# A change to a kernel

A Trainium2 kernel in raw Bass. Each change is traced through the code before it is run; then its result is given, and at the end why.

## The inputs

From the reference program:

~~~python
D_MODEL = 1024
BATCH = 1
SEQ = 256
DEPTH = 2
F32 = jnp.float32
RMS_EPS = 1e-6
NEG = -1e30
N_ATTN_HEADS = 8
ATTN_HEAD_DIM = 64
ATTN_WIDTH = N_ATTN_HEADS * ATTN_HEAD_DIM
REL_BUCKETS = 32
REL_MAX_DIST = 1024
SSD_HEADS = 24
SSD_HEAD_DIM = 64
SSD_INNER = SSD_HEADS * SSD_HEAD_DIM
SSD_GROUPS = 4
SSD_STATE = 128
SSD_CONV = 4
SSD_CHUNK = 128
SSD_XBC = SSD_INNER + 2 * SSD_GROUPS * SSD_STATE
SWA_KV_HEADS = 2
SWA_WINDOW = 128
SWA_BLOCK = 128
GDN_HEADS = 12
GDN_HEAD_DIM = 128
GDN_INNER = GDN_HEADS * GDN_HEAD_DIM
GDN_CONV = 4
GDN_CHUNK = 64
MOBA_BLOCK = 256
MOBA_TOPK = 3
MOBA_QBLOCK = 128
FFN_DIM = 2816
FFN_CONV = 3
MIX_WIDTH = SSD_INNER + ATTN_WIDTH
AB_SIZES = (SSD_INNER, SSD_XBC, SSD_HEADS, ATTN_WIDTH, SWA_KV_HEADS * ATTN_HEAD_DIM, SWA_KV_HEADS * ATTN_HEAD_DIM)
AB_COLS = sum(AB_SIZES)
AB_SPLITS = tuple(int(v) for v in np.cumsum(AB_SIZES)[:-1])
CD_COLS = sum(CD_SIZES)
CD_SPLITS = tuple(int(v) for v in np.cumsum(CD_SIZES)[:-1])
~~~

The reference program's inputs, by name, type and shape:

~~~text
x: float32 [1, 256, 1024]
c: float32 [1, 1024]
rel_bias: float32 [32, 8]
norm_w: float32 [2, 4, 1024]
ada_w: float32 [2, 1024, 6144]
ada_b: float32 [2, 6144]
ab_w_in: float32 [1, 1024, 4888]
ab_w_out: float32 [1, 2048, 1024]
ssd_conv_w: float32 [1, 4, 2560]
ssd_conv_b: float32 [1, 2560]
ssd_dt_bias: float32 [1, 24]
ssd_a_log: float32 [1, 24]
ssd_d: float32 [1, 24]
ssd_norm_w: float32 [1, 1536]
swa_sinks: float32 [1, 8]
cd_w_in: float32 [1, 1024, 7704]
cd_w_out: float32 [1, 2048, 1024]
gdn_conv_w: float32 [1, 4, 4608]
gdn_dt_bias: float32 [1, 12]
gdn_a_log: float32 [1, 12]
gdn_norm_w: float32 [1, 128]
ffn_w_up: float32 [2, 1024, 5632]
ffn_conv_w: float32 [2, 3, 5632]
ffn_conv_b: float32 [2, 5632]
ffn_w_down: float32 [2, 2816, 1024]
~~~

## The kernel

This version passes the check below. Parts that the changes do not touch are left out, as marked.

~~~python
from contextlib import ExitStack
import numpy as np
import concourse.bass as bass
from concourse import mybir
F32 = mybir.dt.float32
F32R = mybir.dt.float32r
ACT = mybir.ActivationFunctionType
ALU = mybir.AluOpType
AX = mybir.AxisListType
ds = bass.ds
P = 128
D_MODEL, SEQ = 1024, 256
DT = D_MODEL // P
NB = SEQ // P
AH, AD = 8, 64
SSD_H, SSD_P, SSD_G = 24, 64, 4
HPG = SSD_H // SSD_G
GH, GD, GC = 12, 128, 64
FT = 2816 // P
NEG = -1e30
EPS_COL = 1e-6
XBC_T, ZT, GQ_T, MIX_T = 20, 12, 36, 16
def layout():
    parts, n = {}, 0
    for name, count in (("dt0", 1), ("conv0", XBC_T), ("q0", 4), ("k0", 1), ("v0", 1), ("z0", ZT), ("out0", MIX_T),
                        ("up0", 2 * FT), ("down0", FT), ("dt1", 1), ("conv1", GQ_T), ("q1", 4), ("k1", 4), ("v1", 4),
                        ("z1", ZT), ("out1", MIX_T), ("up1", 2 * FT), ("down1", FT)):
# ... lines 28 to 30 left out
PARTS, UNITS = layout()
ADA_UNITS = 2 * 6 * DT
ADA_WITH = {"q0": 16, "k0": 20, "out0": 40, "down0": 52, "q1": 72, "k1": 76, "out1": 80, "down1": 92}
# ... lines 34 to 41 left out
PRM_G = -(-PRM_COLS // P)
# ... lines 43 to 45 left out
CST, CST_COLS = {}, 0
# ... lines 47 to 49 left out
    CST[_name] = CST_COLS
# ... lines 51 to 83 left out
def build(nc, w_dram, ada_dram, x_dram, prm_dram, row_dram, cst_dram, bucket_dram, rel_dram, scratch, out_dram):
    with ExitStack() as ctx:
        sem = lambda name: ctx.enter_context(nc.semaphore(name))
        cursor = [-(-nc.sbuf_base // 32) * 32]
        def sb(name, shape, dt=F32, at=None):
            size = int(np.prod(shape[1:])) * 4
            off = cursor[0] if at is None else at
            t = nc.alloc_sbuf_tensor_at(name, [P] + list(shape[1:]), dt, offset=off)
            if at is None:
                cursor[0] += -(-size // 32) * 32
            return t
        def region(size):
            at = -(-cursor[0] // 32) * 32
# ... lines 97 to 103 stand in the diff
        w_hi = sb("w_hi", [P, 4, 4, P], F32R)
        w_lo = sb("w_lo", [P, 4, 4, P], F32R)
        cst = sb("cst", [P, CST_COLS])
        prm = sb("prm", [P, PRM_G * P])
        rows = sb("rows", [P, ROW_COLS])
        mods = sb("mods", [P, 2, 6, DT])
        gain = sb("gain", [P, 2, 4, DT])
# ... lines 111 to 113 left out
        a_hi = sb("a_hi", [P, 22, SEQ], F32R, at=at_hi)
        a_lo = sb("a_lo", [P, 22, SEQ], F32R, at=at_lo)
        arena = region(78 * KB)
# ... lines 117 to 122 left out
        ada_sum = sb("ada_sum", [P, 2, 2, P], at=extra + 10 * KB)
        assert cursor[0] <= nc.sbuf_usable_end, (cursor[0], nc.sbuf_usable_end)
        conv0 = sb("conv0", [P, XBC_T, SEQ], at=arena)
# ... lines 126 to 133 stand in the diff
        prm_rows = sb("prm_rows", [P, PRM_G, P], at=arena + 20 * KB)
        bucket = sb("bucket", [P, 2, 384], at=arena + 24 * KB)
        rel = sb("rel", [P, 8], at=arena + 20 * KB + PRM_G * 512)
        bias_vec = sb("bias_vec", [P, 2, 384], at=arena + 27 * KB)
# ... lines 138 to 144 left out
        bias = sb("bias", [P, AH, SEQ], at=arena + 48 * KB)
# ... lines 146 to 177 left out
        PB = [ctx.enter_context(nc.psum_tensor(f"proj{i}", [P, 512], F32)) for i in range(4)]
        AB = [ctx.enter_context(nc.psum_tensor(f"acc{i}", [P, 512], F32)) for i in range(4)]
        BANKS = PB + AB
        ada_ps = AB[3]
        def C(name, a=0, n=None, p0=0, p1=P):
            n = n or 128
# ... lines 184 to 189 stand in the diff
        w_landed = [sem(f"w_landed{i}") for i in range(4)]
        ada_landed = [sem(f"ada_landed{i}") for i in range(8)]
        w_rounded, w_split, w_used = sem("w_rounded"), sem("w_split"), sem("w_used")
        ada_terms, ada_added, mods_read = sem("ada_terms"), sem("ada_added"), sem("mods_read")
# ... lines 194 to 202 stand in the diff
        dt_copied, dt_turned, v0_copied, v0_turned = (sem(n) for n in ("dt_copied", "dt_turned", "v0_copied", "v0_turned"))
        up_first, up_taps, gelu_done, prod_done, g_rounded, g_ready = (
            sem(n) for n in ("up_first", "up_taps", "gelu_done", "prod_done", "g_rounded", "g_ready"))
        s_scored, s_biased, s_max, s_exp, s_norm = (sem(n) for n in ("s_scored", "s_biased", "s_max", "s_exp", "s_norm"))
        s_turned, s_copied, s_out, s_rounded, s_ready = (
            sem(n) for n in ("s_turned", "s_copied", "s_out", "s_rounded", "s_ready"))
        gate_abs, gate_exp, gate_ln, gate_ready = (sem(n) for n in ("gate_abs", "gate_exp", "gate_ln", "gate_ready"))
        d_item_mm, d_item, d_cum_mm, d_cum, d_tail, d_xd = (sem(n) for n in ("ssd_item_mm", "ssd_item", "ssd_cum_mm", "ssd_cum", "ssd_tail", "ssd_xd"))
        d_decay_mm, d_diff, d_decay, d_mmat, d_y_mm, d_y = (
            sem(n) for n in ("ssd_decay_mm", "ssd_diff", "ssd_decay", "ssd_mmat", "ssd_y_mm", "ssd_y"))
        d_gated, d_sq, d_sum, d_root, d_inv, d_spread, d_mix, d_rounded, mix_ready = (
# ... lines 214 to 228 left out
        freed = {}
        totals = {}
        for name, (n0, cnt) in PARTS.items():
# ... lines 232 to 243 left out
        banks = {n: BANKS[bank_id(n)] for n in freed}
        before = {n: max((m for m in freed if m < n and bank_id(m) == bank_id(n)), default=None) for n in freed}
        def units(e, name, step):
            cnt = PARTS[name][1]
            for k in range(min(4, cnt)):
                step(k, 0, k)
            span = 8 if name[:-1] == "down" else 4
            groups = 0 if name[:-1] == "out" else max(cnt - 4, 0) // span
            if groups > 0:
                with e.Fori(0, groups) as g:
                    i = g * (span // 4)
                    for j in range(4, 4 + span):
                        step(4 * i + j, i, j)
            for k in range(min(4, cnt) + span * groups, cnt):
                step(k, 0, k)
        def w_half(n, a):
            s = (2 * n + a) % 4
            return w_hi[:, s], w_lo[:, s], raw[:, n % 4, 4 * a:4 * a + 4]
        def ada_slots(m, count=1):
# ... lines 263 to 266 left out
        ada_pair = lambda m: ADA_SUMMED.index(m) // 2
        names = {}
        def S(name, a=0, n=48, p0=0, p1=P):
# ... lines 270 to 275 stand in the diff
            return ap.rearrange("p (a t) -> p a t", a=1)
# ... lines 277 to 291 stand in the diff
            count = {"k0": 0, "down0": 20}.get(name, 4)
            return k >= count if isinstance(k, int) else count <= 4
# ... lines 294 to 298 left out
        def _(sp):
            def load_w(n, i=0):
                if n >= 4:
                    sp.wait_ge(w_split, 8 * i + 2 * n - 6)
# ... lines 303 to 377 left out
                    load_ada(56 + k)
            for k in range(8, 12):
# ... lines 380 to 386 stand in the diff
                load_ada(m)
            stream(n_q1 - 4, n_q1 + 4)
# ... lines 389 to 392 left out
            sp.wait_ge(c_o, 12)
# ... lines 394 to 401 left out
            stream(n_out1 + 15, n_up1 + 4)
# ... lines 403 to 411 stand in the diff
                return pe.matmul(out, a, b, start=start, stop=stop, skip_group_check=True)
            def ada_unit(m, bank, first=False):
                pe.wait_ge(ada_landed[m % 8], 16 * (m // 8 + 1))
# ... lines 415 to 450 stand in the diff
                for b in range(NB):
                    last = mm(bank[:, SEQ + 24 * b:SEQ + 24 * b + 24], dt_rows[:, b * P:b * P + P], C("ident", 0, 24))
                last.then_inc(dt_turned, 1)
            def project(name, some=None, done=0):
                n0 = PARTS[name][0]
                def step(k, i, j):
                    if isinstance(k, int) and k < done:
                        return
                    n = n0 + j
                    if before[n] is not None:
                        s, at, per = freed[before[n]]
                        pe.wait_ge(s, 4 * per * i + at)
                    for a in range(2):
                        pe.wait_ge(w_split, 8 * i + 2 * n + a + 1)
                        hi, lo, _ = w_half(n, a)
                        for q in range(4):
                            t = 4 * a + q
                            for p_, (u, v) in enumerate(((hi, h_hi), (hi, h_lo), (lo, h_hi))):
                                last = mm(banks[n][:, 0:SEQ], u[:, q], v[:, t], t == 0 and p_ == 0, t == 7 and p_ == 2)
# ... lines 470 to 476 stand in the diff
                    for k in some:
                        step(k, 0, k)
            def project_values(some):
                n0, cnt = PARTS["v1"]
                for k in some:
                    if k == 0:
                        for n in (n0, n0 + 1):
                            s, at, _ = freed[before[n]]
                            pe.wait_ge(s, at)
                    for a in range(2):
                        pe.wait_ge(w_split, 2 * (n0 + k) + a + 1)
                        hi, lo, _ = w_half(n0 + k, a)
                        t = 2 * k + a
                        for p_, (u, v) in enumerate(((hi, h_hi), (hi, h_lo), (lo, h_hi))):
                            for b in range(NB):
# ... lines 492 to 516 stand in the diff
                return last
            def spread_rows(out, cols):
# ... lines 519 to 537 stand in the diff
                    last = mm(AB[q][:, :], C("reverse"), hankels[layer][:, 2 * q:2 * q + 2, :])
# ... lines 539 to 801 left out
            pe.wait_ge(in_landed[0], 16)
            pe.wait_ge(in_landed[1], 16)
            for g in range(PRM_G):
                last = pe.transpose(PB[g // 4][:, (g % 4) * P:(g % 4 + 1) * P], prm_rows[:, g, :], C("ident"))
            last.then_inc(prm_turned, 1)
# ... lines 807 to 826 stand in the diff
            project("k0")
# ... lines 828 to 845 stand in the diff
            pe.wait_ge(conv_taps, 3 * (XBC_T + GQ_T))
            for k in range(4):
                project("q1", some=(k,))
# ... lines 849 to 854 left out
                    lengths(9 + 2 * k)
# ... lines 856 to 870 stand in the diff
            def link(ins):
                chain[0] += 1
                ins.then_inc(act_step, 1)
                act.wait_ge(act_step, chain[0])
            def round_half(n, a, i=0):
                if n >= UNITS:
                    return
                if a == 0:
                    act.wait_ge(w_landed[n % 4], 16 * i + 16 * (n // 4 + 1))
                if 2 * n + a >= 4:
                    act.wait_ge(w_used, 8 * i + 2 * n + a - 3)
                hi, _, src = w_half(n, a)
                act.activation(hi, src, ACT.Copy).then_inc(w_rounded, 1)
            def stream(name, before=None, after=None, some=None):
# ... lines 885 to 890 stand in the diff
                        act.nop(nofuse=True)
                        before(k, i, j, banks[n][:, 0:SEQ])
                    round_half(n + 2, 1, i)
                    if after is not None and j:
                        after(k - 1, i, j - 1)
# ... lines 896 to 914 left out
            def up(layer):
                base = 2 * FT * layer
                def first(k, i, j, ps):
# ... lines 918 to 921 left out
                    act.activation((yv if half else yg)[:, s], ps, ACT.Identity, bias=b, scale=w).then_inc(up_first, 1)
                def finish(k, i, j):
# ... lines 924 to 928 left out
                    else:
                        act.wait_ge(prod_done, FT * layer + pair + 1)
                        act.nop(nofuse=True)
                        act.activation(a_hi[:, ds(pair, 1), :], prod[:, s:s + 1], ACT.Copy).then_inc(g_rounded, 1)
# ... lines 933 to 964 stand in the diff
                    stream("v1", some=(0, 1))
                act.wait_ge(s_max, layer + 1)
                for h in range(AH):
                    act.activation(scores[:, h, 0:SEQ], scores[:, h, 0:SEQ], ACT.Exp, bias=S("neg_max", h, 1),
                                   accum_out=S("prob_sum", h, 1)).then_inc(s_exp, 1)
                    act.activation(scores[:, h, SEQ:384], scores[:, h, SEQ:384], ACT.Exp, bias=S("neg_max", 8 + h, 1),
                                   accum_out=S("prob_sum", 8 + h, 1)).then_inc(s_exp, 1)
# ... lines 972 to 1048 left out
            def square(n):
                if n >= 3:
                    act.wait_ge(n_sum, n - 2)
                act.activation(g_sq[:, n % 3], conv1[:, 2 * n:2 * n + 2], ACT.Square).then_inc(n_sq, 1)
# ... lines 1053 to 1114 left out
            def mixer(layer):
# ... lines 1116 to 1128 left out
                else:
# ... lines 1130 to 1133 left out
                    for k in range(8):
# ... lines 1135 to 1141 left out
                        if k == 6:
                            act.wait_ge(n_sum, 12)
                            act.activation(S("l2", 0, 48), PB[2][:, 0:48], ACT.Sqrt, bias=EPS).then_inc(n_root, 1)
# ... lines 1145 to 1150 left out
                stream(f"out{layer}")
            act.wait_ge(prm_ready, 1)
# ... lines 1153 to 1172 stand in the diff
            def link(ins):
                chain[0] += 1
                ins.then_inc(dve_step, 1)
                dve.wait_ge(dve_step, chain[0])
            def fl(ap):
                return ap.rearrange("p a b -> p (a b)")
            def split_half(n, a, i=0):
                if n >= UNITS:
                    return
                hi, lo, src = w_half(n, a)
                dve.wait_ge(w_rounded, 8 * i + 2 * n + a + 1)
                dve.tensor_tensor(lo, src, hi.bitcast(F32), ALU.subtract).then_inc(w_split, 1)
            def ada_term(m, k, i=0):
                p = ada_pair(m)
                dst, w, c_ = ada_sum[:, p % 2], ada_slots(m, 2)[0][:, :, k], c_cols[:, k:k + 1]
                if k == 0:
# ... lines 1189 to 1192 left out
                    dve.tensor_scalar(dst, w, c_, None, ALU.mult).then_inc(ada_terms, 1)
                else:
                    dve.wait_ge(ada_terms, 8 * p + k + 16 * i)
                    dve.scalar_tensor_tensor(dst, w, c_, dst, ALU.mult, ALU.add).then_inc(ada_terms, 1)
            def stream(name, work=None, after=None, some=None):
                n0, cnt = PARTS[name]
# ... lines 1199 to 1204 stand in the diff
                        halves.pop(0)()
                        ada_term(m, t + 1, i)
                        halves.pop(0)()
                        ada_term(m, t + 2, i)
                        ada_term(m, t + 3, i)
                    if work is not None:
# ... lines 1211 to 1216 stand in the diff
                    units(dve, name, step)
# ... lines 1218 to 1271 left out
            def read_mods(a, b, bank):
                dve.wait_ge(ada_added, b)
                m = mods[:, :, :, :].rearrange("p l s k -> p (l s k)")
                dve.tensor_tensor(m[:, a:b], bank[:, a:b], prm[:, PRM["ada_b"] + a:PRM["ada_b"] + b], ALU.add).then_inc(mods_read, 1)
            def make_gain(layer, which, mods_at):
                dve.wait_ge(mods_read, mods_at)
                c = PRM["norm"] + (4 * layer + which) * 8
                w, g = prm[:, c:c + 8], gain[:, layer, which]
                section = {0: 1, 1: 2, 2: 4, 3: 5}[which]
                m = mods[:, layer, section]
                if which % 2 == 0:
# ... lines 1283 to 1324 stand in the diff
                    stream("v1", some=(0, 1))
                dve.wait_ge(bias_ready, layer + 1)
# ... lines 1327 to 1332 left out
                dve.wait_ge(s_biased, 2 * (n8 + AH))
# ... lines 1334 to 1627 left out
            dve.memset(rel[32:33, :], 1.0).then_inc(rel_ones, 1)
            dve.wait_ge(prm_turned, 1)
            dve.tensor_copy(prm[:, 0:512], PB[0][:, :])
            dve.tensor_copy(prm[:, 512:PRM_G * P], PB[1][:, 0:PRM_G * P - 512]).then_inc(prm_ready, 1)
            dve.wait_ge(c_ready, 1)
# ... lines 1633 to 1672 stand in the diff
            pool.wait_ge(s_ready, 8)
# ... lines 1674 to 1677 left out
            for b in range(NB):
                t = conv1[:, 0:GH, b * P:b * P + P]
                pool.tensor_tensor(t, t, egc[:, b * GH:b * GH + GH], ALU.mult).then_inc(g_scaled, 1)
# ... lines 1681 to 1686 left out
def unit_columns(w, first, count, width=P):
# ... lines 1688 to 1693 left out
def kernel(**inputs):
# ... lines 1695 to 1704 left out
        both = np.stack([unit_columns(w, 0, FT), unit_columns(w, FT * P, FT)], axis=2)
# ... lines 1706 to 1713 left out
    prm = np.concatenate([prm, np.zeros((PRM_G * P - PRM_COLS, P), np.float32)]).reshape(PRM_G, P, P).transpose(1, 0, 2)
    rows = np.concatenate([v[k].reshape(1, -1) for k in ("ssd_dt_bias", "ssd_a_log", "ssd_d", "swa_sinks", "gdn_dt_bias",
# ... lines 1716 to 1730 stand in the diff
~~~

## The check

Each version is built for the chip and then run in the instruction-level simulator with its race detector on. The run must end, and the outputs must be finite and agree with the reference within bounds. A version can fail by a data race, a semaphore race, a deadlock, NaN or inf, wrong values, a read of memory that it has not written, or a refusal by the build. The simulator fills memory that was never written with NaN and refuses most reads of bytes that still belong to an earlier tile.

## Change 1, to the kernel above

~~~diff
--- before.py
+++ after.py
@@ -97,7 +97,7 @@
             cursor[0] = at + size
             return at
         KB = 1024
-        x = sb("x", [P, DT, SEQ])
+        x = sb("x", [P, NB, D_MODEL])
         h_hi = sb("h_hi", [P, DT, SEQ], F32R)
         h_lo = sb("h_lo", [P, DT, SEQ], F32R)
         raw = sb("raw", [P, 4, 8, P])
@@ -126,8 +126,12 @@
         conv1 = sb("conv1", [P, GQ_T, SEQ], at=arena)
         convs = (conv0, conv1)
         zs = sb("zs", [P, ZT, SEQ], at=arena + 36 * KB)
-        sq = sb("sq", [P, DT, SEQ], at=arena)
-        yr = sb("yr", [P, DT, SEQ], at=arena + 8 * KB)
+        y_junk = sb("y_junk", [P, NB, 2, 512], at=arena)
+        x_junk = sb("x_junk", [P, NB, D_MODEL], at=arena)
+        yr = sb("yr", [P, DT, SEQ], at=arena)
+        yn = sb("yn", [P, NB, 2, 512], at=arena + 8 * KB)
+        diag = sb("diag", [P, NB, P], at=arena + 22 * KB)
+        g_low, g_high = (sb(f"g_rows{i}", [P, 2, 512], at=arena + at * KB) for i, at in enumerate((16, 60)))
         yg = sb("yg", [P, 2, SEQ], at=arena + 24 * KB)
         yv = sb("yv", [P, 2, SEQ], at=arena + 26 * KB)
         prod = sb("prod", [P, 2, SEQ], at=arena + 28 * KB)
@@ -184,6 +188,7 @@
             return cst[p0:p1, CST[name] + a:CST[name] + a + n]
         EPS = cst[:, CST["eps"]:CST["eps"] + 1]
         acc = lambda k: AB[k // 2][:, (k % 2) * SEQ:(k % 2 + 1) * SEQ]
+        y_bank = lambda a, b: AB[2 * b + a]
         tile_at = lambda k: k if k < 12 else k + 6
         in_landed = [sem(f"in_landed{i}") for i in range(5)]
         bias_vec_stored, hankel_landed, out_stored = sem("bias_vec_stored"), sem("hankel_landed"), sem("out_stored")
@@ -194,9 +199,11 @@
         act_step, dve_step = sem("act_step"), sem("dve_step")
         rel_ones, prm_turned, prm_ready, c_ready = (sem(n) for n in ("rel_ones", "prm_turned", "prm_ready", "c_ready"))
         vec_mm, vec_copied, hankel_mm, bias_ready = (sem(n) for n in ("vec_mm", "vec_copied", "hankel_mm", "bias_ready"))
-        squares, sums, roots, scaled, h_rounded, h_ready, x_ready = (
-            sem(n) for n in ("squares", "sums", "roots", "scaled", "h_rounded", "h_ready", "x_ready"))
-        inv_rms, spread, y_scaled = sem("inv_rms"), sem("spread"), sem("y_scaled")
+        gain_made, g_spread, g_copied = (sem(n) for n in ("gain_made", "g_spread", "g_copied"))
+        y_first, y_sqd, y_part, y_root, y_scaled, x_ready = (
+            sem(n) for n in ("y_first", "y_sqd", "y_part", "y_root", "y_scaled", "x_ready"))
+        x_sq, x_root, x_diag, x_turned, h_plain, h_scaled, h_rounded, h_ready = (
+            sem(n) for n in ("x_sq", "x_root", "x_diag", "x_turned", "h_plain", "h_scaled", "h_rounded", "h_ready"))
         z_silu, zeroed, c_zeroed = sem("z_silu"), sem("zeroed"), sem("c_zeroed")
         dt_read, conv_first, conv_taps, conv_done = (sem(n) for n in ("dt_read", "conv_first", "conv_taps", "conv_done"))
         copied = sem("copied")
@@ -270,6 +277,8 @@
             names.setdefault(name, len(names))
             assert len(names) <= 36
             return small[p0:p1, names[name], a:a + n]
+        NORM_AT = {"y_ms": 0, "y_part": 4, "y_rms": 6, "y_inv": 8, "x_ms": 10, "x_rms": 12, "x_inv": 14, "root_table": 16}
+        M = lambda name, a, n: S("norm", NORM_AT[name] + a, n)
         def bc(ap, *shape):
             return ap.broadcast_to(list(shape))
         def one(ap):
@@ -277,15 +286,18 @@
         last_copy = {q: freed[PARTS[q][0] + PARTS[q][1] - 1][1] for q in ("k0", "v0", "z0", "k1", "v1", "z1")}
         O_BANK = (AB[3], PB[2])
         Y_BANK = (AB[2], AB[3], PB[2])
-        FIRST_AFTER = [PARTS[q][0] % 4 for q in ("dt0", "up0", "up0", "dt1", "dt1", "up1", "up1", "up1")]
-        SUM_BANK = [PB[(f + 2) % 4] for f in FIRST_AFTER]
-        ROW_BANK = [PB[(f + 3) % 4] for f in FIRST_AFTER]
-        ADA_BANK = {"q0": PB[3], "k0": PB[3], "v0": PB[3], "out0": PB[2], "down0": PB[0], "q1": PB[3], "k1": PB[3], "v1": PB[3],
-                    "out1": PB[1], "down1": PB[2]}
-        ADA_AFTER = {("q0", 3): 16, ("k0", 0): 18, ("v0", 0): 20, ("down0", 3): 52, ("down0", 21): 70, ("q1", 3): 72,
-                     ("k1", 1): 74, ("k1", 3): 76, ("v1", 1): 78, ("down1", 3): 92, ("down1", 21): 94}
-        for k in range(5, 17, 2):
-            ADA_AFTER["out0", k], ADA_AFTER["out1", k] = 40 + k - 5, 80 + k - 5
+        POSTS = ("out0", "down0", "out1", "down1")
+        G_BANKS = ((PB[0], PB[1]), (PB[1], PB[3]), (PB[0], PB[3]), (PB[1], PB[3]))
+        G_ROWS = (g_low, g_low, g_high, g_low)
+        ADA_BANK = {"q0": PB[3], "k0": PB[3], "v0": PB[3], "out0": PB[2], "down0": PB[0], "q1": PB[3], "k1": PB[3],
+                    "v1": PB[3], "out1": PB[1], "down1": PB[2]}
+        ADA_AFTER = {("q0", 3): 16, ("k0", 0): 18, ("v0", 0): 20, ("down0", 20): 70, ("q1", 3): 72,
+                     ("k1", 1): 74, ("k1", 3): 76, ("v1", 1): 78, ("down1", 3): 92, ("down1", 4): 94}
+        for k in (5, 7, 9, 11, 13, 14):
+            ADA_AFTER["out0", k], ADA_AFTER["out1", k] = 40 + k // 2 * 2 - 4, 80 + k // 2 * 2 - 4
+        ADA_AFTER["out0", 14], ADA_AFTER["out1", 14] = 50, 90
+        for k in range(3, 20, 2):
+            ADA_AFTER["down0", k] = 52 + k - 3
         def k_tail(name, k):
             if name[:-1] == "out":
                 return not 2 <= k < 14
@@ -380,7 +392,7 @@
                 load_w(n_down0 + 8 + k)
                 load_ada(60 + k)
             stream(n_down0 + 20, n_q1 - 20)
-            sp.wait_ge(x_ready, 2 * DT)
+            sp.wait_ge(x_ready, 4)
             hankel_load(1)
             for m in range(72, 76):
                 stream(n_q1 - 20 + 4 * (m - 72), n_q1 - 16 + 4 * (m - 72))
@@ -403,9 +415,10 @@
             for m in range(92, 96):
                 load_ada(m)
             stream(n_up1 + 4, UNITS)
-            sp.wait_ge(x_ready, 4 * DT)
-            sp.dma_start(out_dram, x[:, :, :]).then_inc(out_stored, 16)
-            sp.wait_ge(out_stored, 16)
+            for b in range(NB):
+                sp.wait_ge(x_ready, 7 + b)
+                sp.dma_start(out_dram[:, b], x[:, b]).then_inc(out_stored, 16)
+            sp.wait_ge(out_stored, 32)
         @block.tensor
         def _(pe):
             def mm(out, a, b, start=True, stop=True):
@@ -415,36 +428,36 @@
                 for k in range(8):
                     last = mm(bank[:, 0:P], ada_slots(m)[0][:, 0, k], c_silu[:, k, C_COL - m:C_COL - m + P], first and k == 0, k == 7)
                 last.then_inc(ada_added, 1)
-            def ada_sums(m, i, bank, first=False):
+            def ada_sums(m, bank, first=False):
                 p = ada_pair(m)
-                pe.wait_ge(ada_terms, 8 * p + 8 + 16 * i)
-                if not isinstance(i, int):
-                    pe.nop(nofuse=True)
+                pe.wait_ge(ada_terms, 8 * p + 8)
                 for q in range(2):
-                    last = mm(bank[:, 0:P], ada_sum[:, p % 2, q], C("pick", P - 1 - m - q) if isinstance(i, int) else
-                              cst[:, ds(CST["pick"] + P - 1 - m - q - 4 * i, P)], first and q == 0, True)
+                    last = mm(bank[:, 0:P], ada_sum[:, p % 2, q], C("pick", P - 1 - m - q), first and q == 0, True)
                 last.then_inc(ada_added, 2)
-            def ada_with(name, k, i, j):
+            def ada_with(name, k):
                 if isinstance(k, int) and (name, k) in ADA_AFTER:
                     m = ADA_AFTER[name, k]
-                    ada_sums(m, 0, ADA_BANK[name], m in (16, 40, 52, 72, 80, 92))
-                elif name in ADA_WITH and not k_tail(name, k) and not isinstance(k, int) and j % 2:
-                    ada_sums(ADA_WITH[name] + j - 3, i, ADA_BANK[name])
+                    ada_sums(m, ADA_BANK[name], m in (16, 40, 52, 72, 80, 92))
             def project_pair(n, norm):
                 for m in (n, n + 1):
                     if before[m] is not None:
                         s, at, _ = freed[before[m]]
                         pe.wait_ge(s, at)
                 for t in range(8):
+                    a, q = t // 4, t % 4
+                    pe.wait_ge(h_rounded, 8 * norm + t + 1)
+                    for m in (n, n + 1):
+                        if q == 0:
+                            pe.wait_ge(w_split, 2 * m + a + 1)
+                        hi, lo, _ = w_half(m, a)
+                        mm(banks[m][:, 0:SEQ], hi[:, q], h_hi[:, t], t == 0, False)
+                        mm(banks[m][:, 0:SEQ], lo[:, q], h_hi[:, t], False, False)
                     pe.wait_ge(h_ready, 8 * norm + t + 1)
                     for m in (n, n + 1):
-                        if t % 4 == 0:
-                            pe.wait_ge(w_split, 2 * m + t // 4 + 1)
-                        hi, lo, _ = w_half(m, t // 4)
-                        for p_, (u, v) in enumerate(((hi, h_hi), (hi, h_lo), (lo, h_hi))):
-                            last = mm(banks[m][:, 0:SEQ], u[:, t % 4], v[:, t], t == 0 and p_ == 0, t == 7 and p_ == 2)
-                            if (m, t, p_) in ((n, 3, 2), (n, 7, 2), (n + 1, 7, 0), (n + 1, 7, 2)):
-                                last.then_inc(w_used, 1)
+                        last = mm(banks[m][:, 0:SEQ], w_half(m, a)[0][:, q], h_lo[:, t], False, t == 7)
+                        if m == n and q == 3:
+                            last.then_inc(w_used, 1)
+                last.then_inc(w_used, 2)
             def turn_dt(layer):
                 bank = banks[PARTS[f"dt{layer}"][0]]
                 pe.wait_ge(dt_copied, layer + 1)
@@ -470,7 +483,7 @@
                         last.then_inc(w_used, 1)
                     if name[:-1] == "conv" and isinstance(k, int) and k == 1:
                         turn_dt(int(name[-1]))
-                    ada_with(name, k, i, j)
+                    ada_with(name, k)
                 if some is None:
                     units(pe, name, step)
                 else:
@@ -492,25 +505,40 @@
                                 last = mm(V_BANK[b][:, :], v[:, t, b * P:b * P + P], u.rearrange("p a b -> p (a b)"),
                                           t == 0 and p_ == 0, t == 7 and p_ == 2)
                         last.then_inc(w_used, 1)
-                    ada_with("v1", k, 0, k)
-            def accumulate(name, ready, first_ready, at):
+                    ada_with("v1", k)
+            def accumulate(post, ready, first_ready, at):
+                name = POSTS[post]
                 n0, cnt = PARTS[name]
-                def step(k, i, j):
-                    n = n0 + j
-                    if ready is not None:
-                        pe.wait_ge(ready, first_ready + k + 1)
+                for k in range(cnt):
+                    n, s = n0 + k, at(k)
+                    pe.wait_ge(ready, first_ready + k + 1)
                     for a in range(2):
-                        pe.wait_ge(w_split, 8 * i + 2 * n + a + 1)
-                        hi, lo, _ = w_half(n, a)
-                        for q in range(4):
-                            t = 4 * a + q
-                            s = at(k)
-                            for p_, (u, v) in enumerate(((hi, a_hi), (hi, a_lo), (lo, a_hi))):
-                                last = mm(acc(t), u[:, q], v[:, ds(s, 1), :], j == 0 and p_ == 0 and t % 2 == 0,
-                                          j == cnt - 1 and p_ == 2)
+                        pe.wait_ge(w_split, 2 * n + a + 1)
+                        hi, lo = (w.rearrange("p a b -> p (a b)") for w in w_half(n, a)[:2])
+                        for b in range(NB):
+                            t = slice(b * P, b * P + P)
+                            mm(y_bank(a, b)[:, :], a_hi[:, s, t], hi, k == 0, False)
+                            mm(y_bank(a, b)[:, :], a_lo[:, s, t], hi, False, False)
+                            last = mm(y_bank(a, b)[:, :], a_hi[:, s, t], lo, False, k == cnt - 1)
+                            if k == cnt - 1 and (a, b) == (1, 0):
+                                last.then_inc(y_first, 1)
                         last.then_inc(w_used, 1)
-                    ada_with(name, k, i, j)
-                units(pe, name, step)
+                    ada_with(name, k)
+                    if k == (13 if cnt == MIX_T else 19):
+                        spread_gain(post)
+            def spread_gain(post):
+                layer, which = post // 2, 2 * (post % 2) + 1
+                pe.wait_ge(gain_made, 4 * layer + which + 1)
+                for k in range(DT):
+                    last = mm(G_BANKS[post][k // 4][:, (k % 4) * P:(k % 4) * P + P], bc(gain[:, layer, which, k:k + 1], P, P), C("ident"))
+                last.then_inc(g_spread, 1)
+            def turn_x(norm):
+                for b in range(NB):
+                    pe.wait_ge(x_diag, 2 * norm + b + 1)
+                    for k in range(DT):
+                        last = mm(acc(k)[:, b * P:b * P + P], x[:, b, k * P:k * P + P], diag[:, b])
+                        if b and k % 2:
+                            last.then_inc(x_turned, 1)
             def column_sums(out, tile, col, start, stop):
                 for b in range(NB):
                     last = mm(out[:, 0:P], tile[:, b * P:b * P + P], C("pick", P - 1 - col - b), start and b == 0, stop)
@@ -519,19 +547,12 @@
                 for b in range(NB):
                     last = mm(out[:, b * P:b * P + P], bc(cols[:, b:b + 1], P, P), C("ident"))
                 return last
-            def keep_busy(event, count, width):
-                n = PARTS[("dt0", "up0", "up0", "dt1", "dt1", "up1", "up1")[event]][0]
-                s, at, _ = freed[before[n]] if before[n] is not None else (prm_ready, 1, 1)
+            def keep_busy(name, count):
+                n = PARTS[name][0]
+                s, at, _ = freed[before[n]]
                 pe.wait_ge(s, at)
                 for _ in range(count):
-                    mm(PB[FIRST_AFTER[event]][:, 0:width], C("ident"), cst[:, 0:width])
-            def root_mean_square(event):
-                for k in range(DT):
-                    pe.wait_ge(squares, event * DT + k + 1)
-                    last = column_sums(SUM_BANK[event], sq[:, k], 0, k == 0, k == DT - 1)
-                last.then_inc(sums, 1)
-                pe.wait_ge(inv_rms, event + 1)
-                spread_rows(ROW_BANK[event], S("inv_rms", 0, 2)).then_inc(spread, 1)
+                    mm(banks[n][:, :], C("ident"), cst[:, 0:512])
             def bias_tiles(layer):
                 pe.wait_ge(hankel_landed, 16 * (layer + 1))
                 for q in range(4):
@@ -807,20 +828,19 @@
             pe.wait_ge(c_ready, 1)
             for m in range(16):
                 if m not in ADA_SUMMED:
-                    ada_unit(m, AB[3], first=m == 0)
+                    ada_unit(m, PB[3], first=m == 0)
                 elif m % 2 == 0:
-                    ada_sums(m, 0, AB[3])
+                    ada_sums(m, PB[3])
+                if m == 9:
+                    turn_x(0)
             pe.wait_ge(in_landed[4], 32)
             pe.wait_ge(rel_ones, 1)
             for v in range(2):
-                last = mm(AB[v][0:AH, 0:384], rel[0:33, :], bucket[0:33, v, :])
+                last = mm(PB[1 + v][0:AH, 0:384], rel[0:33, :], bucket[0:33, v, :])
             last.then_inc(vec_mm, 1)
-            pe.wait_ge(prm_ready, 1)
-            root_mean_square(0)
-            pe.wait_ge(mods_read, 1)
+            pe.wait_ge(vec_copied, 1)
             project_pair(PARTS["dt0"][0], 0)
             project("conv0", done=1)
-            pe.wait_ge(vec_copied, 1)
             bias_tiles(0)
             pe.wait_ge(conv_taps, 3 * XBC_T)
             project("q0")
@@ -828,18 +848,14 @@
             project("v0")
             attention(0)
             ssd()
-            accumulate("out0", mix_ready, 0, lambda k: k if not isinstance(k, int) or k < 12 else k + 6)
-            root_mean_square(1)
-            keep_busy(1, 2, 512)
-            root_mean_square(2)
-            keep_busy(2, 2, 256)
+            accumulate(0, mix_ready, 0, tile_at)
+            keep_busy("up0", 4)
+            turn_x(1)
             project_pair(PARTS["up0"][0], 1)
             project("up0", done=2)
-            accumulate("down0", g_ready, 0, lambda k: k)
-            root_mean_square(3)
-            keep_busy(3, 2, 512)
-            root_mean_square(4)
-            keep_busy(4, 2, 256)
+            accumulate(1, g_ready, 0, lambda k: k)
+            keep_busy("dt1", 4)
+            turn_x(2)
             project_pair(PARTS["dt1"][0], 2)
             project("conv1", done=1)
             bias_tiles(1)
@@ -856,15 +872,12 @@
             unit_lengths()
             attention(1)
             gdn()
-            accumulate("out1", mix_ready, MIX_T, lambda k: k if not isinstance(k, int) or k < 12 else k + 6)
-            root_mean_square(5)
-            keep_busy(5, 2, 512)
-            root_mean_square(6)
-            keep_busy(6, 2, 256)
+            accumulate(2, mix_ready, MIX_T, tile_at)
+            keep_busy("up1", 4)
+            turn_x(3)
             project_pair(PARTS["up1"][0], 3)
             project("up1", done=2)
-            accumulate("down1", g_ready, FT, lambda k: k)
-            root_mean_square(7)
+            accumulate(3, g_ready, FT, lambda k: k)
         @block.scalar
         def _(act):
             chain = [0]
@@ -885,6 +898,14 @@
                 n0, cnt = PARTS[name]
                 def step(k, i, j):
                     n = n0 + j
+                    if name in POSTS:
+                        if isinstance(k, int) and k == cnt - 1:
+                            return
+                        round_half(n + 2, 0, i)
+                        round_half(n + 2, 1, i)
+                        if isinstance(k, int) and k == cnt - 2:
+                            gain_rows(POSTS.index(name))
+                        return
                     round_half(n + 2, 0, i)
                     if before is not None:
                         act.wait_ge(w_used, 8 * i + 2 * n + 2)
@@ -933,32 +954,58 @@
                 stream(f"up{layer}", first, finish)
             def copy_unit(fn, dst):
                 return lambda k, i, j, ps: act.activation(dst(k), ps, fn).then_inc(copied, 1)
-            def root(event, scale=1.0 / D_MODEL):
-                act.wait_ge(sums, event + 1)
-                act.activation(S("rms", 0, 2), SUM_BANK[event][:, 0:2], ACT.Sqrt, bias=EPS, scale=scale).then_inc(roots, 1)
-            def pre_norm(event, layer, which, after):
-                for q in range(4):
-                    if after is None:
-                        if q == 0:
-                            act.wait_ge(in_landed[2], 16)
+            def gain_rows(post):
+                act.wait_ge(g_spread, post + 1)
+                for a in range(2):
+                    act.activation(G_ROWS[post][:, a], G_BANKS[post][a][:, :], ACT.Copy).then_inc(g_copied, 1)
+                act.activation(M("root_table", 0, 1), EPS, ACT.Sqrt)
+            def post_norm(post):
+                end = 2 * sum(PARTS[POSTS[post]])
+                def square(a, b):
+                    act.activation(y_junk[:, b, a], y_bank(a, b)[:, :], ACT.Square, scale=D_MODEL ** -0.5,
+                                   accum_out=M("y_ms", 2 * a + b, 1)).then_inc(y_sqd, 1)
+                def root(b):
+                    act.wait_ge(y_sqd, 4 * post + 3 + b)
+                    act.wait_ge(y_part, post + 1)
+                    act.activation(M("y_rms", b, 1), M("y_ms", 2 + b, 1), ACT.Sqrt, bias=M("y_part", b, 1)).then_inc(y_root, 1)
+                act.wait_ge(w_used, end - 1)
+                square(0, 0)
+                act.wait_ge(y_scaled, 4 * post + 1)
+                square(0, 1)
+                act.wait_ge(y_first, post + 1)
+                square(1, 0)
+                root(0)
+                act.wait_ge(y_scaled, 4 * post + 3)
+                square(1, 1)
+                root(1)
+                round_half(end // 2 + 1, 0)
+            def pre_norm(norm, first_unit):
+                layer, which = norm // 2, norm % 2
+                for b in range(NB):
+                    if norm == 0:
+                        act.wait_ge(in_landed[2], 16)
                     else:
-                        act.wait_ge(x_ready, 8 * after + 2 * q + 2)
-                    act.activation(sq[:, 2 * q:2 * q + 2], x[:, 2 * q:2 * q + 2], ACT.Square).then_inc(squares, 2)
-                if after is None:
-                    round_half(0, 0)
-                    round_half(0, 1)
-                    round_half(1, 0)
-                    round_half(1, 1)
-                root(event)
-                norm = 2 * layer + which
+                        act.wait_ge(x_ready, 2 * norm - 1 + b)
+                    act.activation(x_junk[:, b], x[:, b], ACT.Square, scale=D_MODEL ** -0.5, accum_out=M("x_ms", b, 1)).then_inc(x_sq, 1)
+                    act.wait_ge(x_sq, 2 * norm + b + 1)
+                    act.activation(M("x_rms", b, 1), M("x_ms", b, 1), ACT.Sqrt, bias=EPS).then_inc(x_root, 1)
+                if norm == 0:
+                    for n in range(2):
+                        round_half(n, 0)
+                        round_half(n, 1)
+                else:
+                    round_half(first_unit + 1, 1)
+                act.wait_ge(gain_made, 4 * layer + 2 * which + 1)
                 for k in range(DT):
-                    act.wait_ge(scaled, DT * norm + k + 1)
-                    act.activation(h_hi[:, k], yr[:, k], ACT.Identity, bias=mods[:, layer, 3 * which, k:k + 1]).then_inc(h_rounded, 1)
-            def post_norm(event, name):
-                for q in range(4):
-                    act.wait_ge(w_used, 2 * (PARTS[name][0] + PARTS[name][1]) - (1 if q < 2 else 0))
-                    act.activation(sq[:, 2 * q:2 * q + 2].rearrange("p a t -> p (a t)"), AB[q][:, :], ACT.Square).then_inc(squares, 2)
-                root(event)
+                    m = k // 2
+                    act.wait_ge(x_turned, 4 * norm + m + 1)
+                    g, shift = gain[:, layer, 2 * which, k:k + 1], mods[:, layer, 3 * which, k:k + 1]
+                    if m % 2 == 0:
+                        act.activation(h_hi[:, k], acc(k), ACT.Identity, bias=shift, scale=g).then_inc(h_rounded, 1)
+                        act.activation(yr[:, k], acc(k), ACT.Identity, bias=shift, scale=g).then_inc(h_plain, 1)
+                    else:
+                        act.wait_ge(h_scaled, 4 * norm + k // 4 * 2 + k % 2 + 1)
+                        act.activation(h_hi[:, k], yr[:, k], ACT.Copy).then_inc(h_rounded, 1)
             def attention(layer):
                 n8 = AH * layer
                 if layer:
@@ -1153,20 +1200,20 @@
             act.wait_ge(c_zeroed, 1)
             act.activation(c_cols[:, :], prm[:, PRM["c"]:PRM["c"] + 8], ACT.Silu)
             act.activation(c_silu[:, :, C_COL], prm[:, PRM["c"]:PRM["c"] + 8], ACT.Silu).then_inc(c_ready, 1)
-            pre_norm(0, 0, 0, None)
+            pre_norm(0, PARTS["dt0"][0])
             mixer(0)
-            post_norm(1, "out0")
-            pre_norm(2, 0, 1, 0)
+            post_norm(0)
+            pre_norm(1, PARTS["up0"][0])
             up(0)
             stream("down0")
-            post_norm(3, "down0")
-            pre_norm(4, 1, 0, 1)
+            post_norm(1)
+            pre_norm(2, PARTS["dt1"][0])
             mixer(1)
-            post_norm(5, "out1")
-            pre_norm(6, 1, 1, 2)
+            post_norm(2)
+            pre_norm(3, PARTS["up1"][0])
             up(1)
             stream("down1")
-            post_norm(7, "down1")
+            post_norm(3)
         @block.vector
         def _(dve):
             chain = [0]
@@ -1199,6 +1246,9 @@
                 def step(k, i, j):
                     n = n0 + j
                     halves = [lambda a=a: split_half(n + 2, a, i) for a in range(2)]
+                    if name in POSTS and isinstance(k, int) and k == cnt - 1:
+                        late_gains(name)
+                        return
                     if name in ADA_WITH and not k_tail(name, k):
                         m, t = ADA_WITH[name] + j // 2 * 2 - 2 * (name[:-1] == "out"), 4 * (j % 2)
                         ada_term(m, t, i)
@@ -1211,6 +1261,9 @@
                         work(k, i, j, banks[n][:, 0:SEQ], halves)
                     for half in halves:
                         half()
+                    if name == "down1" and isinstance(k, int) and k == 3:
+                        read_mods(92, 96, PB[2])
+                        make_gain(1, 3, 7)
                     if after is not None and j:
                         after(k - 1, i, j - 1)
                 if some is None:
@@ -1283,42 +1336,68 @@
                     link(dve.scalar_tensor_tensor(g, m, 1.0, w, ALU.add, ALU.mult))
                 else:
                     link(dve.tensor_tensor(g, m, w, ALU.mult))
-            def inverse_root(event):
-                dve.wait_ge(roots, event + 1)
-                dve.reciprocal(S("inv_rms", 0, 2), S("rms", 0, 2)).then_inc(inv_rms, 1)
-                dve.wait_ge(spread, event + 1)
-            def pre_norm(event, layer, which):
-                inverse_root(event)
-                norm = 2 * layer + which
+                dve.sem_inc(gain_made, 1)
+            def late_gains(name):
+                if name == "out0":
+                    read_mods(40, 52, PB[2])
+                    make_gain(0, 3, 3)
+                elif name == "down0":
+                    read_mods(52, 72, PB[0])
+                    make_gain(1, 0, 4)
+                    make_gain(1, 1, 4)
+                elif name == "out1":
+                    read_mods(80, 92, PB[1])
+                    make_gain(1, 2, 6)
+            def post_norm(post):
+                end = 2 * sum(PARTS[POSTS[post]])
+                def scaled(a, b):
+                    dve.tensor_tensor(yn[:, b, a], y_bank(a, b)[:, :], G_ROWS[post][:, a], ALU.mult).then_inc(y_scaled, 1)
+                def add(b):
+                    dve.wait_ge(y_root, 2 * post + b + 1)
+                    link(dve.reciprocal(M("y_inv", b, 1), M("y_rms", b, 1)))
+                    dve.wait_ge(y_scaled, 4 * post + 4)
+                    dve.scalar_tensor_tensor(x[:, b], yn[:, b].rearrange("p a c -> p (a c)"), M("y_inv", b, 1), x[:, b],
+                                             ALU.mult, ALU.add).then_inc(x_ready, 1)
+                dve.wait_ge(g_copied, 2 * post + 2)
+                dve.wait_ge(w_used, end - 1)
+                scaled(0, 1)
+                dve.wait_ge(y_sqd, 4 * post + 1)
+                scaled(0, 0)
+                dve.wait_ge(y_sqd, 4 * post + 2)
+                dve.tensor_scalar(M("y_part", 0, 2), M("y_ms", 0, 2), EPS_COL, None, ALU.add).then_inc(y_part, 1)
+                dve.wait_ge(w_used, end)
+                scaled(1, 1)
+                dve.wait_ge(y_sqd, 4 * post + 3)
+                scaled(1, 0)
+                add(0)
+                add(1)
+                split_half(end // 2 + 1, 0)
+            def unit_x(norm, b):
+                dve.wait_ge(x_root, 2 * norm + b + 1)
+                link(dve.reciprocal(M("x_inv", b, 1), M("x_rms", b, 1)))
+                dve.tensor_scalar(diag[:, b], C("ident"), M("x_inv", b, 1), None, ALU.mult).then_inc(x_diag, 1)
+            def pre_norm(norm, first_unit):
+                layer, which = norm // 2, norm % 2
+                if norm:
+                    unit_x(norm, 0)
+                    unit_x(norm, 1)
+                    split_half(first_unit + 1, 1)
+                def plain(k):
+                    dve.wait_ge(x_turned, 4 * norm + k // 2 + 1)
+                    dve.tensor_scalar(yr[:, k], acc(k), gain[:, layer, 2 * which, k:k + 1], mods[:, layer, 3 * which, k:k + 1],
+                                      ALU.mult, ALU.add).then_inc(h_scaled, 1)
                 def rest(k):
+                    if k // 2 % 2 == 0:
+                        dve.wait_ge(h_plain, 4 * norm + k // 4 * 2 + k % 2 + 1)
+                    else:
+                        dve.wait_ge(h_scaled, 4 * norm + k // 4 * 2 + k % 2 + 1)
                     dve.wait_ge(h_rounded, DT * norm + k + 1)
-                    dve.scalar_tensor_tensor(h_lo[:, k], yr[:, k], mods[:, layer, 3 * which, k:k + 1], h_hi[:, k].bitcast(F32),
-                                             ALU.add, ALU.subtract).then_inc(h_ready, 1)
-                for k in range(DT):
-                    dve.scalar_tensor_tensor(yr[:, k], x[:, k], gain[:, layer, 2 * which, k:k + 1], ROW_BANK[event][:, 0:SEQ],
-                                             ALU.mult, ALU.mult).then_inc(scaled, 1)
-                    if k >= 2:
-                        rest(k - 2)
-                rest(DT - 2)
-                rest(DT - 1)
-            def post_norm(event, layer, which):
-                done = 8 * (2 * layer + which)
-                for q in range(4):
-                    dve.wait_ge(squares, DT * event + 2 * q + 2)
-                    for k in (2 * q, 2 * q + 1):
-                        last = dve.tensor_scalar(yr[:, k], acc(k), gain[:, layer, 2 * which + 1, k:k + 1], None, ALU.mult)
-                last.then_inc(y_scaled, 4)
-                inverse_root(event)
-                rows_ = bc(one(ROW_BANK[event][:, 0:SEQ]), P, 2, SEQ)
-                dve.wait_ge(y_scaled, done + 4)
-                def add(q):
-                    dve.wait_ge(y_scaled, done + 5 + q)
-                    dve.tensor_tensor(x[:, 2 * q:2 * q + 2], x[:, 2 * q:2 * q + 2], yr[:, 2 * q:2 * q + 2], ALU.add).then_inc(x_ready, 2)
-                for q in range(4):
-                    dve.tensor_tensor(yr[:, 2 * q:2 * q + 2], yr[:, 2 * q:2 * q + 2], rows_, ALU.mult).then_inc(y_scaled, 1)
-                    if q:
-                        add(q - 1)
-                add(3)
+                    dve.tensor_tensor(h_lo[:, k], yr[:, k], h_hi[:, k].bitcast(F32), ALU.subtract).then_inc(h_ready, 1)
+                for g in (0, 4):
+                    plain(g + 2)
+                    plain(g + 3)
+                    for k in range(g, g + 4):
+                        rest(k)
             def attention(layer):
                 n8 = AH * layer
                 if layer:
@@ -1633,40 +1712,34 @@
             for m in (2, 6, 10, 14):
                 for k in range(8):
                     ada_term(m, k)
+                if m == 6:
+                    unit_x(0, 0)
+                    unit_x(0, 1)
             dve.wait_ge(vec_mm, 1)
             for v in range(2):
-                last = dve.tensor_copy(bias_vec[0:AH, v], AB[v][0:AH, 0:384])
+                last = dve.tensor_copy(bias_vec[0:AH, v], PB[1 + v][0:AH, 0:384])
             last.then_inc(vec_copied, 1)
             for n in range(2):
                 split_half(n, 0)
                 split_half(n, 1)
             dve.wait_ge(prm_ready, 1)
             dve.wait_ge(c_ready, 1)
-            read_mods(0, 16, AB[3])
+            read_mods(0, 16, PB[3])
             make_gain(0, 0, 1)
-            pre_norm(0, 0, 0)
+            pre_norm(0, PARTS["dt0"][0])
             mixer(0)
-            read_mods(40, 52, PB[2])
-            make_gain(0, 3, 3)
-            post_norm(1, 0, 0)
-            pre_norm(2, 0, 1)
+            post_norm(0)
+            pre_norm(1, PARTS["up0"][0])
             up(0)
             stream("down0")
-            read_mods(52, 72, PB[0])
-            make_gain(1, 0, 4)
-            make_gain(1, 1, 4)
-            post_norm(3, 0, 1)
-            pre_norm(4, 1, 0)
+            post_norm(1)
+            pre_norm(2, PARTS["dt1"][0])
             mixer(1)
-            read_mods(80, 92, PB[1])
-            make_gain(1, 2, 6)
-            post_norm(5, 1, 0)
-            pre_norm(6, 1, 1)
+            post_norm(2)
+            pre_norm(3, PARTS["up1"][0])
             up(1)
             stream("down1")
-            read_mods(92, 96, PB[2])
-            make_gain(1, 3, 7)
-            post_norm(7, 1, 1)
+            post_norm(3)
         @block.gpsimd
         def _(pool):
             pool.memset(c_silu[:, :, :], 0.0).then_inc(c_zeroed, 1)
@@ -1716,15 +1789,15 @@
                                                          "gdn_a_log")], axis=1)
     arrays = {
         "w_stream": w_stream, "ada_stream": ada_stream,
-        "x_tiles": np.ascontiguousarray(v["x"][0].T.reshape(DT, P, SEQ).transpose(1, 0, 2)),
+        "x_tiles": np.ascontiguousarray(v["x"][0].reshape(NB, P, D_MODEL).transpose(1, 0, 2)),
         "prm": np.ascontiguousarray(prm), "rows": np.ascontiguousarray(rows),
         "constants": constants(), "buckets": bucket_rows(), "rel_bias": np.ascontiguousarray(v["rel_bias"]),
     }
     nc = bacc.Bacc("TRN2", target_bir_lowering=False, num_devices=1)
     aps = [nc.dram_tensor(f"in_{k}", a.shape, mybir.dt.from_np(a.dtype), kind="ExternalInput").ap() for k, a in arrays.items()]
     scratch = nc.dram_tensor("bias_scratch", (AH, 2, 384), F32).ap()
-    out = nc.dram_tensor("out_tiles", (P, DT, SEQ), F32, kind="ExternalOutput").ap()
+    out = nc.dram_tensor("out_tiles", (P, NB, D_MODEL), F32, kind="ExternalOutput").ap()
     build(nc, *aps, scratch, out)
     r = run_bass_kernel_spmd(nc, [{f"in_{k}": a for k, a in arrays.items()}], core_ids=[0])
     got = r.results[0]["out_tiles"]
-    return np.ascontiguousarray(got.transpose(1, 0, 2).reshape(D_MODEL, SEQ).T).reshape(1, SEQ, D_MODEL)
+    return np.ascontiguousarray(got.transpose(1, 0, 2)).reshape(1, SEQ, D_MODEL)
~~~

### Trace

1. Hunks in order.
- x becomes [P, NB, D_MODEL].
- Arena views: y_junk, x_junk and yr at 0-8 KB, yn at 8-16, g_low at 16-20, diag at 22-23, g_high at 60-64.
- y_bank(a, b) = AB[2b+a]; new semaphores; small columns under "norm".
- G_BANKS, G_ROWS and ADA_AFTER retabled.
- SP: x_ready waits of 4 and 7+b; out stored per b.
- PE: ada_sums static, project_pair split by h_rounded/h_ready, accumulate unrolled with tokens on partitions, new spread_gain and turn_x, keep_busy rewritten, ada and vec banks moved to PB.
- ACT: stream has a POSTS branch, plus gain_rows, post_norm and pre_norm.
- DVE: late_gains, post_norm, unit_x and pre_norm.
- Host: x and out layouts.

2. Shapes. `mm(y_bank(a, b)[:, :], a_hi[:, s, t], hi, ...)`: the stationary operand is [128, 128] and the moving one [128, 512], so the output is 512 fp32, exactly one bank. Half a holds model columns 512a to 512a+511, matching yn[:, b, a] and x[:, b]. Start is set on the first product of k = 0 only, once per bank. turn_x gives x_b^T times diag, which is the transposed and scaled x; acc(k) at b*P is right. These matmuls do not accumulate, so clearing the bank's bits is harmless.

3. Does post_norm collide in PSUM? At w_used = end-1, AB[0] and AB[2] are complete while PE writes AB[1] and AB[3]. ACT squares AB[0] while DVE scales AB[2]. ACT then waits for y_scaled 4post+1 before AB[2], and DVE waits for y_sqd 4post+1 before AB[0]. ACT takes AB[1] after y_first, DVE takes AB[3] after w_used = end, and they swap on y_scaled 4post+3 and y_sqd 4post+3. Each pair is separated. No cycle: y_part needs only two squares, and root(0) needs three squares plus y_part.

4. Statistics. y_ms index 2a+b: columns 0-1 are a = 0, and y_part adds eps to them. The root of y_ms[2+b] + y_part[b] is sqrt(mean + eps), since scale D^-0.5 is squared. x_ready counts 1,2 / 3,4 / 5,6 / 7,8; pre_norm waits 2*norm-1+b, which gives 1,2 for norm 1. SP's 7 and 8 fit.

5. Small views. x_junk and yr share bytes. DVE's first yr write follows x_root for both b, and ACT waits on x_sq. turn_x overwrites AB only after x_diag; DVE issues that after both adds, which waited for both roots and so for all squares. diag against rel at 20 KB + PRM_G*512: PRM_COLS is not printed, so this is not formed.

6. Gains. make_gain increments gain_made in the order (0,0), (0,1) and so on. spread_gain(1) wants 4, made in late_gains("out0"). spread_gain(3) wants 8, made at down1 k = 3. That DVE step blocks until ada_added is 96, so PE must finish k = 4. Unit 4 was split at step 2, unit 5 at step 3 before the block, and the terms for 94 end at step 3. It advances. down0: m = 52 at k = 3, 68 at k = 19, 70 at k = 20, whose terms end at DVE step 19; late_gains runs at k = 21. It advances.

7. Banks of spread_gain, post by post, against keep_busy. The unit starts are dt0 0, conv0 1, q0 21, k0 25, v0 26, z0 27, out0 39, up0 55, down0 99, dt1 121, conv1 122, q1 158, out1 182, up1 198. The removed `FIRST_AFTER = [PARTS[q][0] % 4 ...]` served as keep_busy's bank, so the first banks are up0 55%4 = 3, dt1 121%4 = 1, up1 198%4 = 2. bank_id and the body of layout are left out, but the old ADA banks agree: each was (f+3)%4, namely PB[2], PB[0], PB[1] for f = 3, 1, 2.
- Post 0: G_BANKS PB[0], PB[1]; keep_busy writes PB[3]. Disjoint.
- Post 2: PB[0], PB[3]; keep_busy writes PB[2]. Disjoint.
- Post 1: `(PB[1], PB[3])`; keep_busy("dt1") writes `banks[n][:, :]`, all of PB[1]. Shared.

8. Is the post 1 pair ordered? PE: after down0 k = 19, spread_gain(1) fills PB[1] and PB[3] and increments g_spread to 2. Then k = 20 (unit 119) and k = 21 (unit 120) run, then keep_busy. ACT: at step k = 20 it runs round_half(121, 0) and (121, 1), whose w_used waits are 239 and 240, meaning unit 119 used. Then gain_rows waits g_spread 2 and reads PB[1] into g_low, incrementing g_copied.
 PE's waits after spread_gain are g_ready, w_split up to 242 (unit 120 half 1, rounded at ACT step 19 and split by DVE's step 19), ada_terms for 70, and keep_busy's `pe.wait_ge(s, at)`. Can w_split 242 imply the copy? No: ACT rounds unit 120 one step before gain_rows. Is `freed[before[n]]` later? before[121] is an earlier unit on PB[1], by the mod-4 map up0's unit 97, evacuated before down0 began. Only DVE waits on g_copied, in post_norm, and PE waits on nothing from post_norm until turn_x, which follows keep_busy.
 So keep_busy's identity matmuls into PB[1] and ACT's read of PB[1] are unordered. The Trainium skill's PSUM page treats a TensorE write meeting a ScalarE read in one bank and quadrant as a collision error with wrong read data; a late copy would also take constants instead of gain rows.

9. Remaining overwrites of G banks. Post 0's PB[0] is next written by project_pair for unit 56, after h_rounded, which depends on x_diag and hence on DVE's wait on g_copied. Closed. Post 2's PB[3] is reached the same way. Post 3 has no later writer. The first fill of PB[1] at down0 k = 19 follows up0's reads, since unit 118's split comes after up(0) on both engines.

10. Start-up. PB[3] takes the ada sums, and PB[1] and PB[2] the vectors after `prm_turned`; DVE's copy of PB[1] to prm precedes the ada terms it issues. PE's vector matmul on PB[1] comes after ada_sums, so after that copy. project_pair waits vec_copied.

11. Weighing. The post-norm handshakes, counts and shapes hold. The fault met is the PB[1] pair between gain_rows(1) and keep_busy("dt1"): no semaphore links them on any schedule, so a race detector should report it even if the copy usually finishes first. Some g_high and diag neighbours are unprinted and leave a little doubt. The forecast is a data race on PB[1].

Verdict before the run: it fails with a data race (chance of passing: 12 in 100).

### Result

The version failed with a data race.

~~~text
PsumBankConflict: PSUM bank conflict (core 0): PE WRITE(proj1) and the earlier Activation READ(proj1) both use PSUM bank 1, partitions 0-31, and nothing orders them: the earlier instruction is Activation instruction #521 and engine PE is only synchronized with Activation instructions through #518.
Prior Instruction I-7593 : ACT Activation wait:S[g_spread]>=2 out=[dt.float32@g_rows0_78_set:[[1024, 128], [1, 512]]] in=[dt.float32@proj1_set:[[512, 128], [1, 512]], 0, 1, 0] func=ActivationFunctionType.Copy  update:S[g_copied]++1
Current Instruction I-3230 :  PE Matmult wait:S[up_taps]>=86 out=[dt.float32@proj1_set:[[512, 128], [1, 512]]] in=[dt.float32@cst_55_set:[[1664, 128], [1, 512]], dt.float32@cst_55_set:[[1664, 128], [1, 128]]] start_tensor_calc=True stop_tensor_calc=True tile_size=(128, 128) tile_position=(0, 0) 
~~~

## Trying a fix

Step 8 found it: PE WRITE(proj1) is `keep_busy("dt1", 4)`, Activation READ(proj1) is `gain_rows(1)`, instruction #521, while PE is synchronized through #518. `G_BANKS[1]` must avoid PB[0] (ada) and PB[1] (dt1); PB[2] serves without adding a wait.

~~~diff
--- before.py
+++ after.py
@@ -288,5 +288,5 @@
         Y_BANK = (AB[2], AB[3], PB[2])
         POSTS = ("out0", "down0", "out1", "down1")
-        G_BANKS = ((PB[0], PB[1]), (PB[1], PB[3]), (PB[0], PB[3]), (PB[1], PB[3]))
+        G_BANKS = ((PB[0], PB[1]), (PB[2], PB[3]), (PB[0], PB[3]), (PB[1], PB[3]))
         G_ROWS = (g_low, g_low, g_high, g_low)
         ADA_BANK = {"q0": PB[3], "k0": PB[3], "v0": PB[3], "out0": PB[2], "down0": PB[0], "q1": PB[3], "k1": PB[3],
~~~

The busy matmuls into PB[1] no longer meet the gain copy. PB[2] was last used by up0, whose readers finish before unit 118 is split, and is next written by conv1's first unit after `h_rounded`, which ACT signals after `gain_rows(1)`. No count or space changes. The left-out bank map and the unprinted arena neighbours of `g_high` and `diag` leave the main risk, a second hidden fault. Chance of passing: 87 in 100.

The patched version failed with a data race.

~~~text
RaceCondition: Single-core race (core 0)
WRITE(ada_long_67) without proper synchronization with prior op WRITE(g_rows1_79) which is Activation instruction #998, but this WRITE is only synchronized with Activation instructions through #995. The current op is SDMA packets on HWDGE queue of SP (qSPDynamicHW) engines 0,1,2,3,4,5,6,7,8,9,10,11,12,13,14,15 (#306 on engine 0).
Prior Instruction I-8419 : ACT Activation wait:S[g_spread]>=3 out=[dt.float32@g_rows1_79_set:[[1024, 128], [1, 512]]] in=[dt.float32@proj0_set:[[512, 128], [1, 512]], 0, 1, 0] func=ActivationFunctionType.Copy  update:S[g_copied]++1
[cut]
~~~

### A second try, on top of the first

The first fault is gone; a hidden one shows. In the message, Activation #998 is `gain_rows(2)` copying proj0 into g_rows1 (`g_high`); the SP write to ada_long reaches those bytes, synchronized only through #995. SP streams to `n_up1 + 4`: unit 201 waits w_split 396, unit 197. ACT rounds 197 at out1 k = 13, then 198 (#996, #997), then copies. `load_ada(m)` for 92 to 95 follows and is likely the writer. Change 1 set this off with `g_high` at 60 KB. Waiting for g_copied alone would let the DMA replace rows that DVE still reads. The wait must cover post 2's `scaled` reads of those rows: y_scaled 12 covers all four. Moving `g_high` would need unprinted arena lines. Posts 0, 1 and 3 use `g_low`.

~~~diff
--- before.py
+++ after.py
@@ -413,4 +413,5 @@
                 load_w(n_out1 + 10 + k)
             stream(n_out1 + 15, n_up1 + 4)
+            sp.wait_ge(y_scaled, 12)
             for m in range(92, 96):
                 load_ada(m)
~~~

DVE's twelfth y_scaled follows g_copied 6 and all reads of `g_high`, so the loads come after both the copies and their uses. No deadlock is expected: post 2 needs out1's units, unit 198 and sums through 90, and SP has issued those loads. Later y_scaled increments follow in DVE order. The left-out body of `load_ada` and the still unrun up1 and down1 stages keep some risk of another fault. Chance of passing: 84 in 100.

The patched version passed the check.

The passing run confirms both repairs together; it was not run on a chip. The patch cures both races. `y_scaled` 12 holds all four loads and the stream behind them, giving up their overlap with out1's tail and `post_norm(2)`; `x_ready` 5 would also serve. "must avoid PB[0] (ada) and PB[1] (dt1)" is too strong for PB[1]: `g_copied` 4 before `keep_busy` would do. The second writer, and the need for "unprinted arena lines", were guesses at left-out code.

## Why change 1 failed

The rule that decides the first fault is on the Trainium skill's PSUM page: two engines may not meet unordered in one bank and quadrant. If they overlap on a chip, the page gives an error status and wrong read data. In the starting kernel, the sum bank, the row bank and the bank of `keep_busy` were three different banks.

The second fault follows a rule for SBUF views that share bytes: a DMA from SP may write bytes that another engine has used only after a wait that descends from that engine's last use of the old contents. The starting kernel had no gain rows at 60 KB in the arena, so its `w_split` waits sufficed for those loads.

The trace in hindsight. The forecast was right. Step 8 decided it, with the banks from step 7. Steps 7 and 8 hold where checked. Step 7 inferred the bank map because `bank_id` is left out; the message's `proj1` settles it for unit 121. Step 5 left `diag` against `rel` open on the unprinted `PRM_COLS`; the patched version keeps both at the same addresses and passed. The trace named no second fault. Step 11 left the neighbours of `g_high` in doubt, and the second run showed that doubt to be a real race with `ada_long`.

To carry over. When a change parks new data in PSUM banks or in a shared SBUF arena between phases, list the next write to each of those places, filler matmuls and DMA loads included. For each one that another engine or a DMA makes over contents last used by compute, find a wait that descends from the increment of that last access, or from the increment of a later compute instruction or drain of the same engine, and not only from that engine's earlier work.
